# A change to a kernel

A Trainium2 kernel in Tile. Each change is traced through the code before it is run; then its result is given, and at the end why.

## The inputs

From the reference program:

~~~python
D_MODEL = 1024
BATCH = 1
SEQ = 512
DEPTH = 2
DEC_BATCH = 8
DEC_SEQ = 1
PAST_LEN = 2048
PAGE_SIZE = 128
W_A = D_MODEL // 2
A_GROUP_DIM = 128
G_A = W_A // A_GROUP_DIM
CHUNK = 128
W_B = D_MODEL - W_A
HD_B = 64
H_B = W_B // HD_B
DIL_PATTERNS = ((128, 1), (512, 4), (2048, 16))
WIN_MAX = max(w for w, _ in DIL_PATTERNS)
ATT_BLOCK = 128
N_IN_EVEN = 2 * W_A + 3 * W_B
D_RNN = D_MODEL
RG_BLOCK = 128
RG_HEADS = D_RNN // RG_BLOCK
RG_CONV = 4
RG_C = 8.0
D_FF = 2816
FFN_CONV = 3
N_EVEN = (DEPTH + 1) // 2
N_ODD = DEPTH // 2
EPS = 1e-6
NEG_INF = -1e30
kernel_name = 'hybrid_sgu_dilattn_rglru_convffn_step'
_first_inputs = setup_inputs
_narrow_inputs = setup_inputs
~~~

The reference program's inputs, by name, type and shape:

~~~text
x_prompt: float32 [1, 512, 1024]
x_sample: float32 [8, 1, 1024]
cache_win_k: float32 [1, 8, 2048, 8, 64]
cache_win_v: float32 [1, 8, 2048, 8, 64]
state_rglru_conv: float32 [1, 8, 3, 1024]
state_rglru_h: float32 [1, 8, 1024]
state_ffn_conv: float32 [2, 8, 2, 5632]
c_prompt: float32 [1, 1024]
c_sample: float32 [8, 1024]
w_ada: float32 [2, 1024, 6144]
b_ada: float32 [2, 6144]
w_in_even: float32 [1, 1024, 2560]
ln_v_g: float32 [1, 512]
ln_v_b: float32 [1, 512]
w_sgu: float32 [1, 4, 128, 128]
b_sgu: float32 [1, 4, 128]
w_out_even: float32 [1, 1024, 1024]
w_in_odd: float32 [1, 1024, 2048]
rg_conv_w: float32 [1, 4, 1024]
rg_conv_b: float32 [1, 1024]
rg_w_a: float32 [1, 8, 128, 128]
rg_b_a: float32 [1, 1024]
rg_w_x: float32 [1, 8, 128, 128]
rg_b_x: float32 [1, 1024]
rg_lambda: float32 [1, 1024]
w_out_odd: float32 [1, 1024, 1024]
ffn_w_up: float32 [2, 1024, 5632]
ffn_conv_w: float32 [2, 3, 5632]
ffn_conv_b: float32 [2, 5632]
ffn_w_down: float32 [2, 2816, 1024]
final_g: float32 [1024]
~~~

## The kernel

This version passes the check below. Parts that the changes do not touch are left out, as marked.

~~~python
import math
from contextlib import ExitStack
import concourse.bass as bass
import concourse.tile as tile
from concourse import mybir
from concourse._compat import with_exitstack
F32 = mybir.dt.float32
F32R = mybir.dt.float32r
AF = mybir.ActivationFunctionType
ALU = mybir.AluOpType
AX = mybir.AxisListType
PSUM = bass.MemoryType.PSUM
D = 1024
KD = 8
TP = 512
NS = 8
T = TP + NS
H0 = 256
H1 = T - H0
NF = 44
NPAIR = 22
PAST = 2048
EPS = 1e-6
SCALE = 0.125
ATT_GAP = 3
NHALF = 4
HALF = ((0, H0), (H0, T))
PACK = {}
def _pack_layout():
    off = 0
    for name, n in (("b_ada", 96), ("fcw", 264), ("fcb", 88), ("rcw", 32), ("rcb", 8), ("rba", 8), ("rbx", 8),
                    ("lam", 8), ("h0", 64), ("rst", 192), ("fg", 8), ("w00", 4)):
        PACK[name] = (off, n)
        off += n
    return off
NPACK = _pack_layout()
GROUPS = [(0, 6), (6, 14), (14, 22)]
START = [[0, 1], [2, 3], [4, 5], [6, 7]]
ADA_VECS = [(0, v) for v in (2, 3, 4, 5)] + [(1, v) for v in range(6)]
@with_exitstack
def kernel_body(ctx: ExitStack, tc: tile.TileContext, I: dict, O: dict):
    nc = tc.nc
    cp = ctx.enter_context(tc.tile_pool(name="cp", bufs=1))
    wp = ctx.enter_context(tc.tile_pool(name="wp", bufs=1))
    bp = ctx.enter_context(tc.tile_pool(name="bp", bufs=37))
    sp = ctx.enter_context(tc.tile_pool(name="sp", bufs=2))
# ... lines 47 to 49 left out
    def psum_pools(wide, narrow):
        if psum["ctx"] is not None:
            psum["ctx"].close()
        c = psum["ctx"] = ExitStack()
        n = f"{wide}{narrow}"
        psum["mm"] = c.enter_context(tc.tile_pool(name="pm" + n, bufs=wide, space=PSUM))
        psum["ps"] = c.enter_context(tc.tile_pool(name="pq" + n, bufs=narrow, space=PSUM))
        psum["wide"] = wide
    psum_pools(2, 4)
    uid = [0]
    def nm(s):
        uid[0] += 1
        return f"{s}_{uid[0]}"
    def slot(s, dt=F32):
        return bp.tile([128, T], dt, name=nm(s), tag="b")
    def bank(s="ps"):
        return psum["ps"].tile([128, 512], F32, name=nm(s), tag="ps")
    def acc_tile(s="mm"):
        return psum["mm"].tile([128, 1024], F32, name=nm(s), tag="mm")
    def whole(ps):
        return ps[:, 512 - H0:512 + H1]
    act, vec, pool, pe = nc.scalar, nc.vector, nc.gpsimd, nc.tensor
    ld = nc.sync.dma_start
    st = nc.gpsimd.dma_start
    def stt(out, in0, s, in1, op0, op1):
        vec.scalar_tensor_tensor(out, in0, s, in1, op0=op0, op1=op1)
# ... lines 76 to 78 left out
        def __init__(self, gen, delay):
            self.gen, self.wake, self.done = gen, clock[0] + delay, False
    def spawn(gen, delay=0):
        t = Task(gen, delay)
        tasks.append(t)
        return t
    def tick():
        clock[0] += 1
        for t in list(tasks):
            if t.wake <= clock[0]:
                try:
                    t.wake = clock[0] + (next(t.gen) or 1)
                except StopIteration:
                    t.done = True
                    tasks.remove(t)
    def finish(*ts):
        while any(not t.done for t in ts):
            tick()
    cT = cp.tile([128, 8, 9], F32, name="cT")
    ld(cT, I["cT"])
    warm = cp.tile([128, 512], F32, name="warm")
# ... lines 100 to 103 left out
    pk = cp.tile([128, NPACK], F32, name="pk")
    def P(name, *dims):
        o, n = PACK[name]
        a = pk[:, o:o + n]
        if len(dims) == 2:
            return a.rearrange("p (a b) -> p a b", a=dims[0])
        if len(dims) == 3:
            return a.rearrange("p (a b c) -> p a b c", a=dims[0], b=dims[1])
        return a
    X = cp.tile([128, KD, T], F32, name="X")
    ident = cp.tile([128, 128], F32, name="ident")
    ones = cp.tile([128, 1], F32, name="ones")
    eps = cp.tile([128, 1], F32, name="eps")
    vec.memset(ones, 1.0)
    vec.memset(eps, EPS)
    cpad = cp.tile([128, KD, 32], F32, name="cpad")
    vec.memset(cpad, 0.0)
    act.activation(cpad[:, :, 0:9], cT, AF.Silu)
    fold = cp.tile([128, 36], F32, name="fold")
    MOD = [cp.tile([128, 6, KD, 9], F32, name=f"mod{l}") for l in range(2)]
    HH = cp.tile([128, KD, T], F32R, name="HH")
    HL = cp.tile([128, KD, T], F32R, name="HL")
    fstage = cp.tile([128, NF, 10], F32, name="fstage")
    fscv = cp.tile([128, NF, NS], F32, name="fscv")
    M_VA, M_UA, M_Q, M_K, M_V = 4, 0, 8, 12, 16
# ... lines 129 to 133 left out
    def ffn_stream(l):
        s = []
        for g, (a, b) in enumerate(GROUPS):
            for i in range(a, b):
                s += [("up", l, i), ("up", l, i + NPAIR)]
            s += [("down", l, g, m) for m in range(8)]
        return s
# ... lines 141 to 151 left out
    EARLY = {i + q for i in heads for q in range(3)}
    OWN = [sum(i not in EARLY for i in range(n)) for n in range(len(stream) + 1)]
    W, SPLIT, LOW = {}, {}, {}
    pos = {"ld": 0, "cp": 0, "use": 0, "sp": 0, "lo": 0, "plan": 0, "rel": 0}
    LOAD_AHEAD, SPLIT_AHEAD, RBUFS, WBUFS, LANDED = 5, 2, 3, 4, 5
    def src(key):
        kind = key[0]
        base = {"in0": 0, "out0": 20, "in1": 28, "out1": 44}
        if kind in base:
            return I["w8"][base[kind] + key[1]], 8
        if kind == "up":
            return I["w8"][52 + 44 * key[1] + key[2]], 8
        if kind == "gates":
            return I["wg"][key[1]], 8
        _, l, g, m = key
        a, b = GROUPS[g]
        return I["wd"][l, m, :, a * 128:b * 128], b - a
    def issue_load():
# ... lines 170 to 173 left out
        t = wp.tile([128, 1024], F32, name=nm("wr"), tag="wr", bufs=RBUFS)
# ... lines 175 to 177 left out
        if stream[i][0] in ("up", "down") and i % 2 == 0 and pos["cp"] < len(copies):
            o, s = copies[pos["cp"]]
            ld(o, s)
            pos["cp"] += 1
    def split_parts(i):
        n = W[i][1] * 128
        if stream[i][0] == "gates":
            return [[(wp.tile([128, 1024], F32R, name=nm("wa"), tag="wa", bufs=4), slice(0, n))] for _ in range(2)]
        if i in EARLY:
            return [[(slot(s, F32R), slice(512 * q, 512 * q + 512)) for q in range(2)] for s in ("eh", "el")]
        return [[(wp.tile([128, 1024], F32R, name=nm(s), tag=s, bufs=WBUFS), slice(0, n))] for s in ("wh", "wl")]
    def split_high():
        i = pos["sp"]
        t = W[i][0]
        SPLIT[i] = h, l = split_parts(i)
        for d, c in h:
            act.activation(d[:, 0:c.stop - c.start], t[:, c], AF.Copy)
        pos["sp"] += 1
    def split_low():
        i = pos["lo"]
        t = W.pop(i)[0]
        for (h, c), (l, _) in zip(*SPLIT[i]):
            w = c.stop - c.start
            vec.tensor_tensor(l[:, :w], t[:, c], h[:, :w].bitcast(F32), op=ALU.subtract)
        pos["lo"] += 1
    def issue_split(i):
        while pos["lo"] <= i:
            if pos["sp"] == pos["lo"]:
                while pos["ld"] <= pos["sp"]:
                    issue_load()
                split_high()
            split_low()
    def split_task(i):
        yield 1
        fill_loads()
        while (i not in EARLY and OWN[i] >= OWN[pos["rel"]] + WBUFS or pos["lo"] < i
               or (stream[i][0] == "gates" and not ada_rest.done)):
            yield 1
        while i not in W or i >= pos["sp"] and clock[0] < W[i][2] + LANDED:
            if pos["lo"] > i:
                return
# ... lines 219 to 225 left out
    def fill_loads():
        while pos["ld"] < min(pos["use"] + LOAD_AHEAD, pos["lo"] + RBUFS, len(stream)):
            issue_load()
    def used(n):
        pos["rel"] += n
    def weights():
        i = pos["use"]
        issue_split(i)
        pos["use"] += 1
        pos["plan"] = max(pos["plan"], pos["lo"])
        while pos["plan"] <= min(i + (SPLIT_AHEAD if pos["plan"] not in EARLY else 3), len(stream) - 1):
            spawn(split_task(pos["plan"]))
            pos["plan"] += 1
        return SPLIT.pop(i)
    def mm3(outs, wh, wl, kk, hi, lo, start, stop, lo_last=False):
        terms = ((wh, hi), (wl, hi), (wh, lo)) if lo_last else ((wh, hi), (wh, lo), (wl, hi))
        for n, (w, x) in enumerate(terms):
            c = slice(kk * 128, kk * 128 + 128)
            for t_, s in w:
                if s.start <= c.start < s.stop:
                    v = t_[:, c.start - s.start:c.stop - s.start]
            for o, t in outs:
                pe.matmul(o, v, x[:, t], start=start and n == 0, stop=stop and n == 2)
    T0, T1 = slice(0, H0), slice(H0, T)
    def both(ps):
        return [(ps[:, 512 - H0:512], T0), (ps[:, 512:512 + H1], T1)]
    def proj(his, los, order=None, n=8):
        wh, wl = weights()
        ps = acc_tile()
        ks = order or list(range(n))
        for i, k in enumerate(ks):
            mm3(both(ps), wh, wl, k, his[k], los[k], i == 0, i == len(ks) - 1)
            if i == len(ks) - 1:
                used(1)
            tick()
        return ps
    def proj2(his, los, order=None, n=8, first=None):
        w = weights(), weights()
        p = acc_tile(), acc_tile()
        ks = order or list(range(n))
        for i, q in pair_order(n):
            mm3(both(p[q]), w[q][0], w[q][1], ks[i], his[ks[i]], los[ks[i]], i == 0, i == n - 1)
            if i == n - 1:
                used(1)
                if q == 0:
                    first(p[0])
            tick()
        return p
    def pair_order(n):
        seq = [(0, 0), (1, 0), (0, 1), (1, 1)]
        for i in range(2, n - 2):
            seq += [(i, 0), (i, 1)]
        return seq + [(n - 2, 0), (n - 1, 0), (n - 2, 1), (n - 1, 1)]
    def proj_halves(his, los, ready, done):
# ... lines 280 to 283 left out
        for h in range(2):
            if h:
                ready()
            for i, (k, q) in enumerate(seq):
                mm3([both(p[q])[h]], w[q][0], w[q][1], k, his[k], los[k], k == 0, k == KD - 1)
                if h and k == KD - 1:
# ... lines 290 to 296 left out
    def ada_l0_done():
        return ada_l0[0].done
    ada_q = []
    ada_pos = [0]
    def ada_load_start(g):
        n = 256 * len(START[g])
        c = 512 // n
        r = sum(4 * len(js) for js in START[:g])
        ts = []
        for i in range(KD // c):
            t = slot("wa0")
            ld(t[:, 0:512], I["wada0"][r + i])
            ts += [t[:, n * q:n * q + n] for q in range(c)]
        ada_q.append(ts)
    def mod_add(o, src_, l, v, js):
        n = len(range(KD)[js])
        bb = P("b_ada", 2, 6, 8)[:, l, v, js].unsqueeze(2).to_broadcast([128, n, 9])
        stt(o, src_, 1.0 if v in (1, 4) else 0.0, bb, ALU.add, ALU.add)
    def ada_start(g):
        ts = ada_q.pop(0)
        js, n = START[g], len(START[g])
        ps = bank("ada")
        for k in range(KD):
            for c in range(2 * n):
                pe.matmul(ps[32 * c:32 * c + 32, 0:128], cpad[:, k, :], ts[k][:, 128 * c:128 * c + 128],
                          start=k == 0, stop=k == KD - 1)
            if k == 3:
                yield
        r = 64 * n
        ev = sp.tile([128, 512], F32, name=nm("adae"), tag="adae", bufs=1)
        act.activation(ev[0:r, 0:128], ps[0:r, 0:128], AF.Copy)
        yield
        pt = bank("adat")
        pe.matmul(pt[:, 0:18 * n], ev[0:r, 0:128], fold[0:r, 0:18 * n], start=True, stop=True)
        ptv = pt[:, 0:18 * n].rearrange("p (c r) -> p c r", c=2 * n)
        for v in (1, 0):
            s = slice(js[0], js[-1] + 1)
            mod_add(MOD[0][:, v, s, :], ptv[:, v * n:v * n + n, :], 0, v, s)
    def ada_load(n, k):
        t = wp.tile([128, 1024], F32, name=nm("wa"), tag="wa", bufs=4)
        st(t, I["wada"][n, k])
        return t
    def ada_vec(n, gap, lead):
        l, v = ADA_VECS[n]
        ps = bank("ada")
        ts = [ada_load(n, k) for k in range(4)]
        yield lead
        for k in range(KD):
            t = ts.pop(0)
            for c in range(4):
                pe.matmul(ps[32 * c:32 * c + 32, 0:256], cpad[:, k, :], t[:, 256 * c:256 * c + 256],
                          start=k == 0, stop=k == KD - 1)
            if k + 4 < KD:
                ts.append(ada_load(n, k + 4))
            if k % 2:
                yield gap
        ev = sp.tile([128, 512], F32, name=nm("adae"), tag="adae", bufs=1)
        act.activation(ev[:, 0:256], ps[:, 0:256], AF.Copy)
        yield 2
        pt = bank("adat")
        for h in range(2):
            pe.matmul(pt[:, 36 * h:36 * h + 36], ev[:, 128 * h:128 * h + 128], fold, start=True, stop=True)
        for h in range(2):
            ptv = pt[:, 36 * h:36 * h + 36].rearrange("p (c r) -> p c r", c=4)
            mod_add(MOD[l][:, v, h:KD:2, :], ptv, l, v, slice(h, KD, 2))
        ada_pos[0] += 1
    def ada_seq(ns, gap, lead=None):
        for n in ns:
            yield from ada_vec(n, gap, lead or gap)
            yield 1
    def ada_half(n, k):
        ts = []
        for h in range(2):
            t = slot("wa")
            st(t[:, 0:512], I["wada"][n, k][:, 512 * h:512 * h + 512])
            ts.append(t[:, 0:512])
        return ts
    def ada_pairs(ns, gap):
        def load(n, k):
            if k % 2:
                return [ada_half(n + e, k) for e in range(2)]
            ts = [ada_load(n + e, k) for e in range(2)]
            return [[t[:, 0:512], t[:, 512:1024]] for t in ts]
        for n in ns:
            ps = bank("ada")
            ts = [load(n, k) for k in range(4)]
            yield gap
            for k in range(KD):
                t = ts.pop(0)
                for e in range(2):
                    for h in range(2):
                        c = 64 * e + 32 * h
                        pe.matmul(ps[c:c + 32, :], cpad[:, k, :], t[e][h], start=k == 0, stop=k == KD - 1)
                if k + 4 < KD:
                    ts.append(load(n, k + 4))
                if k % 2:
                    yield gap
            ev = sp.tile([128, 512], F32, name=nm("adae"), tag="adae", bufs=1)
            act.activation(ev, ps, AF.Copy)
            yield 2
            pt = bank("adat")
            for h in range(4):
                pe.matmul(pt[:, 36 * h:36 * h + 36], ev[:, 128 * h:128 * h + 128], fold, start=True, stop=True)
            for e in range(2):
                l, v = ADA_VECS[n + e]
                for h in range(4):
                    ptv = pt[:, 36 * h + 18 * e:36 * h + 18 * e + 18].rearrange("p (c r) -> p c r", c=2)
                    mod_add(MOD[l][:, v, h:KD:4, :], ptv, l, v, slice(h, KD, 4))
            yield 1
    ssq_t = {}
    def ssq(k, t0=0, t1=T):
        ssq_add()
        if k == 0:
            ssq_t["t"] = slot("ssq")
        t = ssq_t["t"]
        q = t if k == 0 else slot("sq")
        act.activation(q[:, t0:t1], X[:, k, t0:t1], AF.Square)
        if k:
            ssq_t["late"] = (t[:, t0:t1], q[:, t0:t1])
    def ssq_add():
        late = ssq_t.pop("late", None)
        if late is not None:
            vec.tensor_tensor(late[0], late[0], late[1], op=ALU.add)
    def rstd_half(half, d1, d2, work=None):
        t = ssq_t["t"]
        ssq_add()
        yield d1
        ps = bank("ssq")
        starts = [HALF[half][0], HALF[half][0] + 128] + ([T - 128] if half else [])
        n = len(starts)
        sd = sp.tile([128, 4], F32, name=nm("sd"), tag="sd")
        for c, o in enumerate(starts):
            pe.matmul(ps[:, c:c + 1], t[:, o:o + 128], ones, start=True, stop=True)
        act.activation(sd[:, 0:n], ps[:, 0:n], AF.Sqrt, bias=eps, scale=1.0 / D)
        if work is not None:
            work()
        vec.reciprocal(sd[:, 0:n], sd[:, 0:n])
        yield d2
        rb = bank("rb")
        for c, o in enumerate(starts):
            o -= HALF[half][0]
            pe.transpose(rb[:, o:o + 128], sd[:, c:c + 1].to_broadcast([128, 128]), ident)
        return rb
    def h_tiles(l, which, half, rb, ks, gap, low=None):
        vsh, vsc = (0, 1) if which == 0 else (3, 4)
        M = MOD[l]
        a = HALF[half][0]
        s = slice(a, a + 256)
        late = None
        for k in list(ks) + [None]:
            if k is not None:
                t = slot("nt")
                stt(t[:, 0:256], X[:, k, s], M[:, vsc, k, 0:1], rb[:, 0:256], ALU.mult, ALU.mult)
                act.activation(HH[:, k, s], t[:, 0:256], AF.Identity, bias=M[:, vsh, k, 0:1])
            if low is not None:
                low()
                low = None
            if late is not None:
                q, u = late
                stt(HL[:, q, s], u[:, 0:256], M[:, vsh, q, 0:1], HH[:, q, s].bitcast(F32), ALU.add, ALU.subtract)
            late = (k, t)
            if gap and k is not None and k != ks[-1]:
                yield gap
    def h_sample_scale(l, which, ks=slice(0, KD)):
        M, v = MOD[l], (1, 4)[which]
        n = len(range(KD)[ks])
        t = sp.tile([128, KD, NS], F32, name=nm("t8"), tag="t8")[:, 0:n]
        vec.tensor_tensor(t, X[:, ks, TP:T], M[:, v, ks, 1:9], op=ALU.mult)
        return t
    def h_sample(l, which, t, rb, ks=slice(0, KD)):
        M, v = MOD[l], (0, 3)[which]
        n = len(range(KD)[ks])
        vec.tensor_tensor(t, t, rb[:, 256:256 + NS].unsqueeze(1).to_broadcast([128, n, NS]), op=ALU.mult)
        vec.tensor_tensor(t, t, M[:, v, ks, 1:9], op=ALU.add)
        act.activation(HH[:, ks, TP:T], t, AF.Copy)
        return lambda: vec.tensor_tensor(HL[:, ks, TP:T], t, HH[:, ks, TP:T].bitcast(F32), op=ALU.subtract)
    def norm_half(l, which, half):
        t8 = h_sample_scale(l, which) if half else None
        rb = yield from rstd_half(half, 5, 2)
        low = h_sample(l, which, t8, rb) if half else None
        yield from h_tiles(l, which, half, rb, range(KD), 1, low)
    def resid(src_, l, vg, m, t0, t1):
        M = MOD[l]
        p1 = min(t1, TP)
        if t1 > TP:
            t = sp.tile([128, NS], F32, name=nm("r8"), tag="r8")
            vec.tensor_tensor(t, src_[:, p1 - t0:t1 - t0], M[:, vg, m, 1:9], op=ALU.mult)
        stt(X[:, m, t0:p1], src_[:, 0:p1 - t0], M[:, vg, m, 0:1], X[:, m, t0:p1], ALU.mult, ALU.add)
        if t1 > TP:
            vec.tensor_tensor(X[:, m, TP:T], X[:, m, TP:T], t, op=ALU.add)
    def out_plain(his, los, l, vg, n):
        p = proj2(his, los, None, n, lambda p0: resid(whole(p0), l, vg, 0, 0, T))[1]
        for m in range(1, 8):
            if m > 1:
                p = proj(his, los, None, n)
            resid(whole(p), l, vg, m, 0, T)
    def out_final(his, los, l, vg, n, order, norm):
        def early(p0):
            resid(whole(p0), l, vg, 0, 0, T)
            ssq(0)
# ... lines 497 to 505 left out
        ks = order or list(range(n))
# ... lines 507 to 526 left out
    def act_preload(f):
        act.preload_act_table(f)
    def split_to(v, name):
        h, l = slot(name + "h", F32R), slot(name + "l", F32R)
        act.activation(h, v, AF.Copy)
        vec.tensor_tensor(l, v, h.bitcast(F32), op=ALU.subtract)
        return h, l
    def split_late(v, name):
        h, l = slot(name + "h", F32R), slot(name + "l", F32R)
        act.activation(h, v, AF.Copy)
        yield 1
        vec.tensor_tensor(l, v, h.bitcast(F32), op=ALU.subtract)
        return h, l
    def ffn_prep(l):
        w = P("fcw", 2, 3, NF)[:, l]
        s0, s1, tmp = (slot("fst")[:, 0:NF * NS].rearrange("p (f b) -> p f b", f=NF) for _ in range(3))
        st(s0, I["fst"][l, :, 0])
        st(s1, I["fst"][l, :, 1])
        yield 8
        st(O["fst"][l], s1)
        vec.tensor_tensor(fscv, s0, w[:, 0, :].unsqueeze(2).to_broadcast([128, NF, NS]), op=ALU.mult)
        vec.tensor_tensor(tmp, s1, w[:, 1, :].unsqueeze(2).to_broadcast([128, NF, NS]), op=ALU.mult)
        vec.tensor_tensor(fscv, fscv, tmp, op=ALU.add)
    def ffn_conv(l, f, ps):
        w = P("fcw", 2, 3, NF)[:, l]
        b = P("fcb", 2, NF)[:, l]
        raw, y = slot("fraw"), slot("fy")
        act.activation(raw, whole(ps), AF.Copy)
        act.activation(y, whole(ps), AF.Identity, bias=b[:, f:f + 1], scale=w[:, 2, f:f + 1])
        yield 1
        stt(y[:, 1:TP], raw[:, 0:TP - 1], w[:, 1, f:f + 1], y[:, 1:TP], ALU.mult, ALU.add)
        stt(y[:, 2:TP], raw[:, 0:TP - 2], w[:, 0, f:f + 1], y[:, 2:TP], ALU.mult, ALU.add)
        vec.tensor_tensor(y[:, TP:T], y[:, TP:T], fscv[:, f, :], op=ALU.add)
        act.activation(fstage[:, f, :], raw[:, TP - 2:T], AF.Copy)
        return y
    def conv_task(l, f, ps, box):
        box.append((yield from ffn_conv(l, f, ps)))
    def glu_task(l, i, pb, box, G, last):
        yb = yield from ffn_conv(l, i + NPAIR, pb)
        s = slot("fs")
        act.activation(s, box[0], AF.Silu)
        if not last:
            yield 1
        vec.tensor_tensor(s, s, yb, op=ALU.mult)
        if last:
            G[i] = split_to(s, "g")
        else:
            yield 1
            G[i] = yield from split_late(s, "g")
    def ffn(l, ready, norm, before_last=None):
        for g, (a, b) in enumerate(GROUPS):
            G, ts = {}, []
            boxes = {}
            tiles = [(i, s) for i in range(a, b) for s in range(2)]
            def evac(i, s, ps):
                if s == 0:
                    spawn(conv_task(l, i, ps, boxes.setdefault(i, [])))
                else:
                    ts.append(spawn(glu_task(l, i, ps, boxes[i], G, i == b - 1)))
            ahead = proj_halves(*Hs, ready, lambda q, ps: evac(*tiles[q], ps)) if a == 0 else 0
            for i, s in tiles[ahead:]:
                evac(i, s, proj(*Hs))
            his, los = LazyList(G, ts, a, 0), LazyList(G, ts, a, 1)
            if g < len(GROUPS) - 1:
                out_plain(his, los, l, 5, b - a)
            else:
                if before_last is not None:
                    before_last()
                t = out_final(his, los, l, 5, b - a, None, norm)
                st(O["fup"][l], fstage)
                return t
    class LazyList:
        def __init__(self, G, ts, a, w):
            self.G, self.ts, self.a, self.w = G, ts, a, w
        def __getitem__(self, k):
            finish(self.ts[k])
            return self.G[self.a + k][self.w]
    def mixer_even(trip, norm):
        qb = [slot("qb")[:, 0:512].rearrange("p (j b r) -> p j b r", j=2, b=NS) for _ in range(2)]
        knew = cp.tile([128, 4, NS], F32, name="knew")
# ... lines 607 to 617 left out
        def v_evac(regions):
            t = slot("vraw")
            for ps, a, b in regions:
                act.activation(t[:, a:b], ps, AF.Copy)
            st(O["vT"][:, len(vraw), :], t)
            vraw.append(t)
# ... lines 624 to 637 left out
        CH, CL = [None] * 8, [None] * 8
        for j in range(4, 8):
            CH[j], CL[j] = slot("ch", F32R), slot("cl", F32R)
        def softmax_rows(s, n, mx):
            vec.tensor_reduce(mx[:, 0:1], s[:, :n], axis=AX.X, op=ALU.max, negate=True)
            act.activation(s[:, :n], s[:, :n], AF.Exp, bias=mx[:, 0:1], scale=1.0, accum_out=mx[:, 1:2])
        def att_pair(j, i, q, k):
            n = 128 * (i + 1)
            m = slice(128 * i, 128 * i + 128)
            rows = (slice(0, 64), slice(64, 128))
            ps = [bank("qk") for _ in range(2)]
            terms = ((0, 0),) if i == 0 else ((1, 1), (1, 2), (2, 1))
            for e, (a, b) in enumerate(terms):
                for h, r in enumerate(rows):
                    pe.matmul(ps[h][:, :n], q[a][r, m], k[b][r, 0:n], start=e == 0, stop=e == len(terms) - 1)
            yield 1
            S, MX = [], []
            for h in range(2):
                s = slot("s")
                mx = sp.tile([128, 2], F32, name=nm("mx"), tag="mx", bufs=6)
# ... lines 658 to 668 left out
            PT = []
            for s in S:
# ... lines 671 to 673 left out
                t = slot("pt")
                act.activation(t[:, :n], pt[:, :n], AF.Copy)
                PT.append(t)
                yield 1
# ... lines 678 to 681 left out
            for b in range(i + 1):
                for hh in range(2):
                    f = 128 * j + 64 * hh
                    pe.matmul(po[64 * hh:64 * hh + 64, 0:128], VT[b][:, f:f + 64],
                              PT[hh][:, 128 * b:128 * b + 128], start=b == 0, stop=b == i)
            c = slice(128 * i, 128 * i + 128)
            act.activation(CH[4 + j][:, c], po[:, 0:128], AF.Copy)
            vec.tensor_tensor(CL[4 + j][:, c], po[:, 0:128], CH[4 + j][:, c].bitcast(F32), op=ALU.subtract)
        qk = {}
        def att_task():
            units = []
            for j in range(4):
                while j not in qk:
                    yield 1
                for i in (3, 2, 1, 0):
                    units.append(spawn(att_pair(j, i, *qk[j])))
                    yield 2 * ATT_GAP + 1 if i == 3 else 2 * ATT_GAP
            while not all(u.done for u in units):
                yield 1
        def qk_evac(j, kind, regions):
            t = slot(kind)
            for ps, a, b in regions:
                act.activation(t[:, a:b], ps, AF.Copy, scale=SCALE if kind == "q" else 1.0)
            if kind == "q":
                vec.tensor_copy(qb[j // 2][0:64, j % 2, :, 2 * j], t[0:64, TP:T])
                vec.tensor_copy(qb[j // 2][64:128, j % 2, :, 2 * j + 1], t[64:128, TP:T])
            else:
                st(O["kT"][:, j, :], t)
                vec.tensor_copy(knew[:, j, :], t[:, TP:T])
            return t, *split_to(t, kind)
# ... lines 712 to 714 left out
        bo = cp.tile([128, 4, NS], F32, name="bo")
        hmask = slot("hmask")[:, 0:512]
        st(hmask, I["hmask"])
        sel = cp.tile([128, 4], F32, name="sel")
        st(sel, I["sel"])
        dmask = cp.tile([NS, 2, 128], F32, name="dmask")
# ... lines 721 to 724 left out
        def fetch(n=2):
            for _ in range(n):
                if len(got) < len(order_):
                    a, q, x, hb = key = order_[len(got)]
                    t = wp.tile([128, 2, 512], F32, name=nm("sg"), tag="wa", bufs=4)
                    if a == "k":
                        st(t[:, :, 0:384], I["kg"][q, x, :, 2 * hb:2 * hb + 2, :])
                    else:
                        st(t, I["vg"][q, x, :, 2 * hb:2 * hb + 2, :])
                    got[key] = t
        probs = {}
        def sample_scores(qd):
# ... lines 737 to 750 left out
            s = slot("ss")
            act.activation(s[:, 0:385], ps[:, 0:385], AF.Copy)
            probs[qd] = s
        def sample_soft(qd):
# ... lines 755 to 758 left out
            mx = sp.tile([128, 2], F32, name=nm("mx"), tag="mx", bufs=6)
# ... lines 760 to 765 left out
            for p in range(3):
                pe.transpose(pt[:, 128 * p:128 * p + 128], s[:, 128 * p:128 * p + 128], ident)
            pe.transpose(pt[0:NS, 384:512], s[:, 384:385].to_broadcast([128, NS]), ident)
            pts = slot("pts")
            act.activation(pts[:, 0:384], pt[:, 0:384], AF.Copy)
            pns = sp.tile([NS, 128], F32, name=nm("pns"), tag="pns")
            vec.tensor_tensor(pns, pt[0:NS, 384:512], dmask[:, qd, :], op=ALU.mult)
# ... lines 773 to 778 left out
                    pe.matmul(po[32 * c:32 * c + 32, :], pts[:, 128 * p + 32 * c:128 * p + 32 * c + 32],
                              got["v", qd, p, c // 2][:, c % 2, :], start=p == 0, stop=False)
                fetch()
                if p < 2:
                    yield 4
            for c in range(4):
                pe.matmul(po[32 * c:32 * c + 32, :], pns[:, 32 * c:32 * c + 32], vnew, start=False, stop=True)
            om = slot("om")
            yield 1
            vec.tensor_tensor(om[:, 0:512], po, hmask, op=ALU.mult)
            probs[qd] = om
        def sample_out(qd):
            om = probs[qd]
            pf = bank("sf")
            for j in range(4):
                pe.matmul(pf[:, 4 * j:4 * j + 4], om[:, 128 * j:128 * j + 128], sel, start=True, stop=True)
            vec.tensor_copy(bo[:, :, 4 * qd:4 * qd + 4], pf[:, 0:16].rearrange("p (j c) -> p j c", j=4))
        def sample_task():
            while not ada_t.done:
                yield 1
            fetch(4)
            while 3 not in qk:
                yield 1
            yield 1
            yield from sample_scores(0)
            s0 = spawn(sample_soft(0))
            yield 3
            yield from sample_scores(1)
            s1 = spawn(sample_soft(1))
            while not s0.done:
                yield 1
            yield 3
            yield from sample_values(0)
            while not s1.done:
                yield 1
            yield 3
            sample_out(0)
            yield from sample_values(1)
            yield 3
            sample_out(1)
            yield 1
            c = slice(TP, T)
            for j in range(4):
                act.activation(CH[4 + j][:, c], bo[:, j, :], AF.Copy)
            for j in range(4):
                vec.tensor_tensor(CL[4 + j][:, c], bo[:, j, :], CH[4 + j][:, c].bitcast(F32), op=ALU.subtract)
        smp = spawn(sample_task())
        def ada_more():
            while not smp.done:
                yield 1
            yield from ada_seq([1], 3)
            yield from ada_seq([2], 4)
        ada_l0.append(spawn(ada_more()))
        for _ in range(3):
            v_evac([(whole(proj(*Hs)), 0, T)])
        spawn(v_task())
        for j in range(1, 4):
            qk[j] = [qk_evac(j, kind, [(whole(proj(*Hs)), 0, T)]) for kind in "qk"]
        va = []
        for j in range(4):
            ps = proj(*Hs)
            t = slot("va")
            act.activation(t, whole(ps), AF.Copy)
            va.append(t)
        vas = slot("vas")[0:NS, 0:512]
        wsg = slot("wsg")[:, 0:512].rearrange("p (g t) -> p g t", g=4)
        bsg = slot("bsg")[:, 0:512].rearrange("p (g t) -> p g t", g=4)
        lng, lnb = slot("lng")[:, 0:512], slot("lnb")[:, 0:512]
        tri = cp.tile([128, 128], F32, name="tri")
        st(tri, I["tri"])
        st(wsg, I["wsg"])
        st(bsg, I["bsg"])
        st(lng, I["lng"].unsqueeze(0).to_broadcast([128, 512]))
        st(lnb, I["lnb"].unsqueeze(0).to_broadcast([128, 512]))
        MIX = []
        def sgu_task():
            for t in va:
                act.activation(t, t, AF.Gelu_apprx_tanh)
            yield 1
            vec.tensor_tensor(wsg, wsg, tri.unsqueeze(1).to_broadcast([128, 4, 128]), op=ALU.mult)
            yield 1
            tiles = []
            mv = sp.tile([128, 5, 2], F32, name="lnmv", tag="lnmv", bufs=1)
            rs = sp.tile([128, 5], F32, name="lnrs", tag="lnrs", bufs=1)
            ex = sp.tile([128, 5], F32, name="lnex", tag="lnex", bufs=1)
            vec.memset(mv, 1.0)
            vec.memset(ex, -0.5)
            for s in range(5):
                p = bank("vat")
                for j in range(4):
                    if s < 4:
                        pe.transpose(p[:, 128 * j:128 * j + 128], va[j][:, 128 * s:128 * s + 128], ident)
                    else:
                        pe.transpose(p[0:NS, 128 * j:128 * j + 128], va[j][:, TP:T], ident)
                r = 128 if s < 4 else NS
                t = slot("vatok")[:, 0:512] if s < 4 else vas
                act.activation(t, p[0:r, :], AF.Copy)
                tiles.append((t, r))
                bs = sp.tile([128, 6], F32, name=nm("bs"), tag="bs")
                vec.bn_stats(bs[0:r], t)
                vec.bn_aggr(mv[0:r, s, :], bs[0:r])
                yield 3
            vec.tensor_scalar(rs, mv[:, :, 1], EPS, None, op0=ALU.add)
            pool.tensor_tensor(rs, rs, ex, op=ALU.pow)
            yield 5
            for s, (t, r) in enumerate(tiles):
                vec.tensor_scalar(t, t, mv[0:r, s, 0:1], rs[0:r, s:s + 1], op0=ALU.subtract, op1=ALU.mult)
                vec.tensor_tensor(t, t, lng[0:r], op=ALU.mult)
                vec.tensor_tensor(t, t, lnb[0:r], op=ALU.add)
                yield 2
            st(O["cvs"], vas)
            yield 2
            pv8 = bank("vas")
            for g in range(4):
                pe.transpose(pv8[:, NS * g:NS * g + NS], vas[:, 128 * g:128 * g + 128], ident[0:NS, 0:NS])
            for g in range(4):
                p = bank("mix")
                for n in range(4):
                    pe.matmul(p[:, 128 * n:128 * n + 128], tiles[n][0][:, 128 * g:128 * g + 128], wsg[:, g, :], start=True, stop=True)
                t = slot("mix")
                vec.tensor_tensor(t[:, 0:TP].rearrange("p (n t) -> p n t", n=4), p.rearrange("p (n t) -> p n t", n=4),
                                  bsg[:, g, :].unsqueeze(1).to_broadcast([128, 4, 128]), op=ALU.add)
                vec.tensor_scalar(t[:, TP:T], pv8[:, NS * g:NS * g + NS], P("w00")[:, g:g + 1], bsg[:, g, 0:1],
                                  op0=ALU.mult, op1=ALU.add)
                MIX.append(t)
                yield 2
        spawn(sgu_task(), 1)
        U = []
        def u_task(j, t):
            while len(MIX) <= j:
                yield 1
            while not att.done:
                yield 1
            act.activation(t, t, AF.Gelu_apprx_tanh)
            yield 1
            vec.tensor_tensor(t, t, MIX[j], op=ALU.mult)
            yield 1
            CH[j], CL[j] = split_to(t, "c")
        for j in range(4):
            ps = proj(*Hs)
            t = slot("ua")
            act.activation(t, whole(ps), AF.Copy)
            U.append(spawn(u_task(j, t), 1))
        finish(att)
# ... lines 923 to 925 left out
            def __init__(self, c):
                self.c = c
            def __getitem__(self, k):
                finish(U[k] if k < 4 else smp)
                return self.c[k]
        def norm_after(h):
            while ada_pos[0] < 3:
                yield 1
            yield from norm(h)
        return out_final(Cat(CH), Cat(CL), 0, 2, 8, order, norm_after)
    gw = []
    def gate_weights():
        finish(ada_rest)
        gw.extend([weights(), weights()])
        used(2)
# ... lines 941 to 943 left out
    scv = cp.tile([128, 8, NS], F32, name="scv")
    tmp = cp.tile([128, 8, NS], F32, name="scvt")
    stage = cp.tile([128, 8, 11], F32, name="rstage")
    hstage = cp.tile([128, 8, 9], F32, name="hstage")
    sq = cp.tile([128, 6, 8], F32, name="spq")
    sp8 = cp.tile([128, 3, 8], F32, name="sp8")
    def rg_prep():
        yield 1
        st(O["rst"], rst[:, :, 1:3, :])
        for i in range(3):
            o = scv if i == 0 else tmp
            vec.tensor_tensor(o, rst[:, :, i, :], cw[:, i, :].unsqueeze(2).to_broadcast([128, 8, NS]), op=ALU.mult)
            if i:
                vec.tensor_tensor(scv, scv, tmp, op=ALU.add)
# ... lines 958 to 961 left out
        vec.tensor_tensor(s, s, lam, op=ALU.min)
        act.activation(e, s, AF.Exp)
        yield 4
        vec.tensor_scalar(s, e, 2.0, None, op0=ALU.add)
        vec.reciprocal(s, s)
        vec.tensor_tensor(s, s, e, op=ALU.mult)
        vec.tensor_tensor(z2, s, s, op=ALU.mult)
        N = 10
# ... lines 970 to 974 left out
        vec.tensor_tensor(acc, acc, s, op=ALU.mult)
        vec.tensor_tensor(acc, acc, mneg, op=ALU.add)
# ... lines 977 to 979 left out
    def mixer_odd(ready, norm):
        XC, XS, R, IX, TT, HS = ([None] * 8 for _ in range(6))
        def x_task(j, ps):
            raw, y = slot("xr"), slot("xc")
            act.activation(raw, whole(ps), AF.Copy)
            act.activation(y, whole(ps), AF.Identity, bias=cb[:, j:j + 1], scale=cw[:, 3, j:j + 1])
            yield 1
            for d in (1, 2, 3):
                stt(y[:, d:TP], raw[:, 0:TP - d], cw[:, 3 - d, j:j + 1], y[:, d:TP], ALU.mult, ALU.add)
            vec.tensor_tensor(y[:, TP:T], y[:, TP:T], scv[:, j, :], op=ALU.add)
            act.activation(stage[:, j, :], raw[:, TP - 3:T], AF.Copy)
            yield 6
            XC[j] = y
            XS[j] = split_to(y, "xs")
        def gate_evac(j, w, ps):
# ... lines 995 to 1002 left out
            else:
                yield 1
                vec.tensor_tensor(t, t, XC[j], op=ALU.mult)
                IX[j] = t
        ts = []
        gts = []
        busy, hold, gate_next = set(), [], [0]
        rec_done = []
        def gates(j):
            while hold or not ts[j].done or clock[0] < gate_next[0]:
                yield 1
            gate_next[0] = clock[0] + 3
# ... lines 1015 to 1025 left out
        def rec_task(js):
            while not all(j in gts or j in busy for j in js):
                yield 1
            hold.append(js)
# ... lines 1030 to 1053 left out
                yield 3
            yield 24
            for j in js:
                act.activation(hstage[:, j, :], HS[j][:, TP - 1:T], AF.Copy)
            if js[-1] == 7:
                st(O["rxr"], stage)
                st(O["rh"], hstage)
        def x_evac(j, ps):
            ts.append(spawn(x_task(j, ps)))
            if j:
                spawn(gates(j - 1), 16 if j < 4 else 6)
        for j in range(proj_halves(*Hs, ready, x_evac), 8):
            x_evac(j, proj(*Hs))
            if j == 4:
                spawn(rec_task(range(0, 4)))
        spawn(rec_task(range(4, 8)))
        spawn(ffn_prep(1), 8)
        Y = [None] * 8
        ys = []
        def y_task(j, ps):
            t = slot("gate")
            if len(rec_done) < 2:
                act.activation(t, whole(ps), AF.Copy)
                while len(rec_done) < 2:
                    yield 1
                act.activation(t, t, AF.Gelu_apprx_tanh)
            else:
                act.activation(t, whole(ps), AF.Gelu_apprx_tanh)
            while HS[j] is None:
                yield 1
            yield 1
            vec.tensor_tensor(t, t, HS[j], op=ALU.mult)
            yield 4
            Y[j] = yield from split_late(t, "y")
        for j in range(8):
            ys.append(spawn(y_task(j, proj(*Hs))))
            if j == 0:
                spawn(gates(7), 3)
        class YL:
            def __init__(self, w):
                self.w = w
            def __getitem__(self, k):
                finish(ys[k])
                return Y[k][self.w]
        return out_final(YL(0), YL(1), 1, 2, 8, None, norm)
    xin = I["xT"]
    for k in range(0, KD, 2):
        ld(X[:, k:k + 2, :], xin[:, k:k + 2, :])
    ld(ident, I["ident"])
    ld(fold, I["fold"])
    ld(P("b_ada"), I["pack"][:, 0:PACK["b_ada"][1]])
    issue_load()
    ada_load_start(0)
# ... lines 1107 to 1116 left out
    sd0 = cp.tile([128, 5], F32, name="sd0")
    rsb = slot("rsb")
    def h_start(g):
        yield from ada_start(g)
        js = slice(START[g][0], START[g][-1] + 1)
        t8 = h_sample_scale(0, 0, js)
        M, c = MOD[0], slice(0, TP)
        ts = []
        for n, k in enumerate(START[g]):
            t = slot("nt")
            stt(t[:, c], X[:, k, c], M[:, 1, k, 0:1], rsb[:, c], ALU.mult, ALU.mult)
            act.activation(HH[:, k, c], t[:, c], AF.Identity, bias=M[:, 0, k, 0:1])
            if n == 0:
                low = h_sample(0, 0, t8, rsb[:, 256:T], js)
            ts.append((k, t))
        if g == 0:
            yield
        for n, (k, t) in enumerate(ts):
            stt(HL[:, k, c], t[:, c], M[:, 0, k, 0:1], HH[:, k, c].bitcast(F32), ALU.add, ALU.subtract)
            if n == 0:
                low()
    hs = [h_start(g) for g in range(4)]
    def step(g):
        next(hs[g], None)
    pss = bank("ssq")
    for c, o in enumerate(blocks):
        pe.matmul(pss[:, c:c + 1], ssq_t["t"][:, o:o + 128], ones, start=True, stop=True)
    act.activation(sd0, pss[:, 0:5], AF.Sqrt, bias=eps, scale=1.0 / D)
    vec.reciprocal(sd0, sd0)
    step(0)
    rb, rb8 = bank("rb"), bank("rb8")
    for c in range(5):
        pe.transpose(rb[:, 128 * c:128 * c + 128] if c < 4 else rb8[:, 0:128], sd0[:, c:c + 1].to_broadcast([128, 128]), ident)
    vec.tensor_copy(rsb[:, 0:TP], rb)
    vec.tensor_copy(rsb[:, TP:T], rb8[:, 128 - NS:128])
    step(0)
# ... lines 1153 to 1160 left out
    trip = [acc_tile(), acc_tile(), (bank("tr0"), bank("tr1"))]
    regs = [both(trip[0]), both(trip[1]), [(trip[2][0][:, 0:H0], T0), (trip[2][1][:, 0:H1], T1)]]
    def part(i, k):
        mm3(regs[i], ws[i][0], ws[i][1], k, Hs[0][k], Hs[1][k], k == 0, k == KD - 1, True)
# ... lines 1165 to 1174 left out
    for g in (1, 2):
# ... lines 1176 to 1184 left out
        if g == 2:
            ld(pk[:, PACK["b_ada"][1]:], I["pack"][:, PACK["b_ada"][1]:])
            for _ in range(2):
                issue_load()
# ... lines 1189 to 1193 left out
    def norm_of(l, which):
        return lambda h: norm_half(l, which, h)
    def after(t):
        return lambda: finish(t)
    trip_regions = [[(whole(trip[0]), 0, T)], [(whole(trip[1]), 0, T)],
                    [(trip[2][0][:, 0:H0], 0, H0), (trip[2][1][:, 0:H1], H0, T)]]
    t = mixer_even(trip_regions, norm_of(0, 1))
    def ada_rest_task():
        yield from ada_seq([3], 6, 24)
        yield from ada_pairs(range(4, 10, 2), 24)
    ada_rest = spawn(ada_rest_task())
    spawn(rg_prep(), 40)
    t = ffn(0, after(t), norm_of(1, 0), gate_weights)
    t = mixer_odd(after(t), norm_of(1, 1))
    fg = P("fg")
    def final(h):
        a, b = HALF[h]
        n = b - a
        done = 4 if h else 0
        def scale(k0, k1, t0, t1):
            for k in range(k0, k1):
                act.activation(X[:, k, t0:t1], X[:, k, t0:t1], AF.Copy, scale=fg[:, k:k + 1])
        scale(done, 6, a, b)
        rb = yield from rstd_half(h, 0 if h else 2, 0 if h else 2, lambda: scale(6, KD, a, b))
        rs = slot("rs")[:, 0:n]
        act.activation(rs, rb[:, 0:n], AF.Copy)
        pool.tensor_tensor(X[:, 6:8, a:b], X[:, 6:8, a:b], rs.unsqueeze(1).to_broadcast([128, 2, n]), op=ALU.mult)
        for i, k in enumerate((0, 2, 4)):
            vec.tensor_tensor(X[:, k:k + 2, a:b], X[:, k:k + 2, a:b],
                              rb[:, 0:n].unsqueeze(1).to_broadcast([128, 2, n]), op=ALU.mult)
            (act.dma_start if i == 1 else ld)(O["yT"][:, k:k + 2, a:b], X[:, k:k + 2, a:b])
        act.dma_start(O["yT"][:, 6:8, a:b], X[:, 6:8, a:b])
        if not h:
            scale(0, 4, H0, T)
    t = ffn(1, after(t), final)
    finish(t)
    while pos["cp"] < len(copies):
        o, s = copies[pos["cp"]]
        ld(o, s)
        pos["cp"] += 1
OUT_SHAPES = {
    "yT": (128, KD, T), "kT": (128, 4, T), "vT": (128, 4, T), "ck": (NS, PAST - 1, 512), "cv": (NS, PAST - 1, 512),
    "cvs": (NS, 512), "rst": (128, 8, 2, NS), "rxr": (128, 8, 11), "rh": (128, 8, 9),
    "fst": (2, 128, NF, NS), "fup": (2, 128, NF, 10),
}
def _layout(inputs):
    import numpy as np
    def f(n):
        return np.asarray(inputs[n])
    def tiles(w):
        k, m = w.shape
        return w.reshape(k // 128, 128, m // 128, 128).transpose(2, 1, 0, 3).reshape(m // 128, 128, k)
    a = {}
    x = np.concatenate([f("x_prompt")[0], f("x_sample")[:, 0]], 0)
    a["xT"] = np.ascontiguousarray(x.reshape(T, KD, 128).transpose(2, 1, 0))
    a["w8"] = np.concatenate([tiles(f("w_in_even")[0]), tiles(f("w_out_even")[0]), tiles(f("w_in_odd")[0]),
                              tiles(f("w_out_odd")[0]), tiles(f("ffn_w_up")[0]), tiles(f("ffn_w_up")[1])], 0)
    a["wd"] = np.stack([tiles(f("ffn_w_down")[l]) for l in range(2)], 0)
    a["wg"] = np.stack([f("rg_w_a")[0].transpose(1, 0, 2).reshape(128, 1024),
                        f("rg_w_x")[0].transpose(1, 0, 2).reshape(128, 1024)], 0)
    wada = f("w_ada")
    start = []
    for js in START:
        w = np.concatenate([wada[0][:, v * D + js[0] * 128:v * D + js[-1] * 128 + 128] for v in (0, 1)], 1)
        c = 512 // w.shape[1]
        start.append(w.reshape(KD // c, c, 128, w.shape[1]).transpose(0, 2, 1, 3).reshape(KD // c, 128, 512))
    a["wada0"] = np.concatenate(start, 0)
    a["wada"] = np.stack([wada[l][:, v * D:v * D + D].reshape(KD, 128, D) for l, v in ADA_VECS], 0)
    parts = {
# ... lines 1263 to 1274 left out
    }
    a["cT"] = np.ascontiguousarray(np.concatenate([f("c_prompt"), f("c_sample")], 0).reshape(9, 8, 128).transpose(2, 1, 0))
    pack = np.zeros((128, NPACK), np.float32)
    for n, (o, w) in PACK.items():
# ... lines 1279 to 1283 left out
    a["lng"], a["lnb"] = np.ascontiguousarray(f("ln_v_g")[0]), np.ascontiguousarray(f("ln_v_b")[0])
    ck, cv = f("cache_win_k")[0].reshape(NS, PAST, 512), f("cache_win_v")[0].reshape(NS, PAST, 512)
    a["ck"], a["cv"] = np.ascontiguousarray(ck), np.ascontiguousarray(cv)
    kg = np.zeros((2, 4, 128, 4, 384), np.float32)
    vg = np.zeros((2, 3, 128, 4, 512), np.float32)
    for p, d in enumerate((1, 4, 16)):
        rows = PAST - d * np.arange(1, 129)
        kk = ck[:, rows].reshape(2, 4, 128, 4, 128)
        kg[..., 128 * p:128 * p + 128] = kk.transpose(0, 3, 4, 1, 2)
        vg[:, p] = cv[:, rows].reshape(2, 4, 128, 512).transpose(0, 2, 1, 3)
    a["kg"], a["vg"] = kg, vg
    a["ident"] = np.eye(128, dtype=np.float32)
# ... lines 1296 to 1305 left out
    a["amask"] = am
    h = np.arange(128) % 32
    a["hmask"] = (h[:, None] == (np.arange(512) // 64)[None, :]).astype(np.float32)
    a["sel"] = ((np.arange(128) // 32)[:, None] == np.arange(4)[None, :]).astype(np.float32)
    b = 4 * np.arange(2)[:, None] + (np.arange(128) // 32)[None, :]
    a["dmask"] = (np.arange(8)[:, None, None] == b[None]).astype(np.float32)
    return a
def kernel(**inputs):
    import numpy as np
    import concourse.bacc as _bacc
    from concourse.bass_utils import run_bass_kernel_spmd as _run
    arrays = _layout(inputs)
    nc = _bacc.Bacc("TRN2", target_bir_lowering=False, num_devices=1)
    ins = {n: nc.dram_tensor("in_" + n, v.shape, F32, kind="ExternalInput").ap() for n, v in arrays.items()}
    outs = {n: nc.dram_tensor("out_" + n, s, F32, kind="ExternalOutput").ap() for n, s in OUT_SHAPES.items()}
    with tile.TileContext(nc) as tc:
        kernel_body(tc, ins, outs)
    r = _run(nc, [{"in_" + n: v for n, v in arrays.items()}], core_ids=[0])
    o = {n: r.results[0]["out_" + n] for n in OUT_SHAPES}
    def tok(t, n):
        return np.ascontiguousarray(t.transpose(2, 1, 0).reshape(t.shape[2], n * 128))
    y = tok(o["yT"], 8)
    k, v = tok(o["kT"], 4), tok(o["vT"], 4)
    H = (8, 64)
    def cache(c, new):
        return np.ascontiguousarray(np.concatenate([c, new[TP:, None, :]], 1).reshape(1, NS, PAST, *H))
    fup = o["fup"].transpose(0, 3, 2, 1).reshape(2, 10, NF * 128)
    f1 = o["fst"].transpose(0, 3, 2, 1).reshape(2, NS, NF * 128)
    ffn_p = np.ascontiguousarray(fup[:, None, 0:2])
    ffn_s = np.ascontiguousarray(np.stack([f1, fup[:, 2:]], 2))
    rx = o["rxr"].transpose(2, 1, 0).reshape(11, D)
    r1 = o["rst"].transpose(3, 2, 1, 0).reshape(NS, 2, D)
    rh = o["rh"].transpose(2, 1, 0).reshape(9, D)
    return (
        np.ascontiguousarray(y[None, :TP]), np.ascontiguousarray(y[TP:, None]),
        np.ascontiguousarray(k[:TP].reshape(1, 1, TP, *H)), np.ascontiguousarray(v[:TP].reshape(1, 1, TP, *H)),
        np.ascontiguousarray(rx[None, None, :3]), np.ascontiguousarray(rh[None, :1]), ffn_p,
        np.ascontiguousarray(o["cvs"].reshape(1, NS, 1, 512)), cache(o["ck"], k), cache(o["cv"], v),
        np.ascontiguousarray(np.concatenate([r1, rx[3:, None]], 1)[None]), np.ascontiguousarray(rh[None, 1:]), ffn_s,
    )
~~~

## The check

Each version is built for the chip and then run in the instruction-level simulator with its race detector on. The run must end, and the outputs must be finite and agree with the reference within bounds. A version can fail by a data race, a semaphore race, a deadlock, NaN or inf, wrong values, a read of memory that it has not written, or a refusal by the build. The simulator fills memory that was never written with NaN and refuses most reads of bytes that still belong to an earlier tile. Tile gives a tile its slot at its first write; tiles of one tag take their slots in the order in which the code first writes them, while other ready work may be reordered; a deadlock over slots is found when the kernel is built. The race detector takes semaphore waits and drains, with what follows from them, as order. Queue order serves between TensorE's matmuls and transposes, except in the row-tile case below; on another engine it does not order a compute instruction's write after an earlier compute instruction's read, whatever the distance. It also counts as data races, when nothing orders them, two engines on one PSUM bank and 32-partition quadrant, reads included; two matmuls from different row tiles of one tiling mode into one bank and quadrant; and two Pool instructions in which different Q7 cores both read or both write the same 16 partitions, the cores being counted from each operand's start partition. A wait on an engine's compute instruction covers its earlier compute instructions. Most reads of SBUF or PSUM bytes last written under another tensor's name are refused, padding included.

## Change 1, to the kernel above

~~~diff
--- before.py
+++ after.py
@@ -336,10 +336,11 @@
         t = wp.tile([128, 1024], F32, name=nm("wa"), tag="wa", bufs=4)
         st(t, I["wada"][n, k])
         return t
+    ada_first = {}
     def ada_vec(n, gap, lead):
         l, v = ADA_VECS[n]
         ps = bank("ada")
-        ts = [ada_load(n, k) for k in range(4)]
+        ts = ada_first.pop(n, None) or [ada_load(n, k) for k in range(4)]
         yield lead
         for k in range(KD):
             t = ts.pop(0)
@@ -797,6 +798,7 @@
             while not ada_t.done:
                 yield 1
             fetch(4)
+            ada_first[1] = [ada_load(1, k) for k in range(4)]
             while 3 not in qk:
                 yield 1
             yield 1
@@ -877,10 +879,10 @@
                 bs = sp.tile([128, 6], F32, name=nm("bs"), tag="bs")
                 vec.bn_stats(bs[0:r], t)
                 vec.bn_aggr(mv[0:r, s, :], bs[0:r])
-                yield 3
+                yield 3 if s < 2 else 2
             vec.tensor_scalar(rs, mv[:, :, 1], EPS, None, op0=ALU.add)
             pool.tensor_tensor(rs, rs, ex, op=ALU.pow)
-            yield 5
+            yield 3
             for s, (t, r) in enumerate(tiles):
                 vec.tensor_scalar(t, t, mv[0:r, s, 0:1], rs[0:r, s:s + 1], op0=ALU.subtract, op1=ALU.mult)
                 vec.tensor_tensor(t, t, lng[0:r], op=ALU.mult)
@@ -1072,7 +1074,9 @@
         ys = []
         def y_task(j, ps):
             t = slot("gate")
+            late = 1
             if len(rec_done) < 2:
+                late += 2 * j
                 act.activation(t, whole(ps), AF.Copy)
                 while len(rec_done) < 2:
                     yield 1
@@ -1081,7 +1085,7 @@
                 act.activation(t, whole(ps), AF.Gelu_apprx_tanh)
             while HS[j] is None:
                 yield 1
-            yield 1
+            yield late
             vec.tensor_tensor(t, t, HS[j], op=ALU.mult)
             yield 4
             Y[j] = yield from split_late(t, "y")
@@ -1215,14 +1219,15 @@
                 act.activation(X[:, k, t0:t1], X[:, k, t0:t1], AF.Copy, scale=fg[:, k:k + 1])
         scale(done, 6, a, b)
         rb = yield from rstd_half(h, 0 if h else 2, 0 if h else 2, lambda: scale(6, KD, a, b))
-        rs = slot("rs")[:, 0:n]
-        act.activation(rs, rb[:, 0:n], AF.Copy)
-        pool.tensor_tensor(X[:, 6:8, a:b], X[:, 6:8, a:b], rs.unsqueeze(1).to_broadcast([128, 2, n]), op=ALU.mult)
-        for i, k in enumerate((0, 2, 4)):
-            vec.tensor_tensor(X[:, k:k + 2, a:b], X[:, k:k + 2, a:b],
-                              rb[:, 0:n].unsqueeze(1).to_broadcast([128, 2, n]), op=ALU.mult)
-            (act.dma_start if i == 1 else ld)(O["yT"][:, k:k + 2, a:b], X[:, k:k + 2, a:b])
-        act.dma_start(O["yT"][:, 6:8, a:b], X[:, 6:8, a:b])
+        dst = O["y%d" % h]
+        for k in range(0, KD, 2):
+            out = wp.tile([128, 1024], F32, name=nm("wa"), tag="wa", bufs=4)[:, 0:2 * n].rearrange("p (k t) -> p k t", k=2)
+            for e in ((0, 1), (1, 2)) if k == 0 else ((0, 2),):
+                c = slice(*e)
+                ks = slice(k + e[0], k + e[1])
+                vec.tensor_tensor(out[:, c, :], X[:, ks, a:b],
+                                  rb[:, 0:n].unsqueeze(1).to_broadcast([128, e[1] - e[0], n]), op=ALU.mult)
+                (act.dma_start if e[0] or k in (4,) else ld)(dst[:, ks, :], out[:, c, :])
         if not h:
             scale(0, 4, H0, T)
     t = ffn(1, after(t), final)
@@ -1232,7 +1237,7 @@
         ld(o, s)
         pos["cp"] += 1
 OUT_SHAPES = {
-    "yT": (128, KD, T), "kT": (128, 4, T), "vT": (128, 4, T), "ck": (NS, PAST - 1, 512), "cv": (NS, PAST - 1, 512),
+    "y0": (128, KD, H0), "y1": (128, KD, H1), "kT": (128, 4, T), "vT": (128, 4, T), "ck": (NS, PAST - 1, 512), "cv": (NS, PAST - 1, 512),
     "cvs": (NS, 512), "rst": (128, 8, 2, NS), "rxr": (128, 8, 11), "rh": (128, 8, 9),
     "fst": (2, 128, NF, NS), "fup": (2, 128, NF, 10),
 }
@@ -1324,7 +1329,7 @@
     o = {n: r.results[0]["out_" + n] for n in OUT_SHAPES}
     def tok(t, n):
         return np.ascontiguousarray(t.transpose(2, 1, 0).reshape(t.shape[2], n * 128))
-    y = tok(o["yT"], 8)
+    y = tok(np.concatenate([o["y0"], o["y1"]], 2), 8)
     k, v = tok(o["kT"], 4), tok(o["vT"], 4)
     H = (8, 64)
     def cache(c, new):
~~~

### Trace

1. The diff, in order.
 - `ada_vec`: takes its first four tiles from a new dict `ada_first` if key n is present. Tag "wa" of `wp`, 4 slots.
 - `sample_task`: after `fetch(4)`, four `ada_load(1, k)` calls, k = 0..3. Tag "wa", Pool-queue DMAs.
 - `sgu_task`: two yields shortened, no buffer touched.
 - `y_task`: the wait before the multiply becomes `late`, 1 or 1 + 2j. Tag "b" tiles live longer.
 - `final`: `rs` in tag "b" and the Pool multiply go; the product lands in new "wa" tiles, and DMAs leave from them to `O["y0"]` or `O["y1"]`.
 - `OUT_SHAPES` and `kernel`: "yT" becomes "y0" (128, 8, 256) and "y1" (128, 8, 264), joined on axis 2.

2. The users of tag "wa" around hunk 2. `fetch` makes `wp.tile([128, 2, 512], F32, name=nm("sg"), tag="wa", bufs=4)` and writes it at once with `st`. `ada_load` makes `wp.tile([128, 1024], ..., tag="wa", bufs=4)` and writes it at once. So both kinds share the same four slots, and code order of the DMAs is the order of first writes.

3. How many "sg" tiles exist. `sample_values` reads `got["v", qd, p, c // 2]` with qd in 0..1, p in 0..2, c // 2 in 0..1, which is 12 distinct "v" keys. The "k" source has shape (2, 4, 128, 4, 384), and `fetch` also serves "k" keys. The definition of `order_` is left out, but it holds at least the 12 "v" keys, and `fetch(4)` issues four tiles. Even if those four were all "v", at least eight remain for later `fetch()` calls; one such call is printed inside `sample_values`.

4. Slots by hand for the new order. `sample_task` first waits for `ada_t.done`, so the earlier ada tiles have their readers in the code.
 - `fetch(4)`: sg0..sg3 take slots 0..3.
 - `ada_load(1, 0..3)`: A0..A3 are next in the tag. Each needs the release of one of sg0..sg3, that is, the sample reads of those tiles.
 - Next `fetch` call: sg4 follows A3 in tag order. It needs a slot, and when its turn comes all four hold A0..A3.
 So sg4 can be written only after some A tile is released.

5. Who releases A0? Question: can its readers run before sg4 is needed? The only readers are in `ada_vec(1, ...)`: `pe.matmul(ps[32 * c:32 * c + 32, 0:256], cpad[:, k, :], t[:, 256 * c:...])`, reached through `ts = ada_first.pop(n, None) or ...`. That generator is started by `ada_more`, which begins `while not smp.done: yield 1` and then `yield from ada_seq([1], 3)`. So these matmuls are emitted after the whole sample task, including `sample_values(0)` and `sample_values(1)`.

6. Could the scheduler lift those matmuls ahead of the sample work, since other ready work may be reordered? The operands `cpad` and A0 would be ready. The output is `ps = bank("ada")`, tag "ps" of the PSUM pool. Tiles of that tag are first written in code order. Before it come the sample's own banks, among them `pf = bank("sf")` in `sample_out(0)` and `sample_out(1)`. `pf` of `sample_out(1)` has as its first write the matmul of `om`, which is `probs[qd]` from `sample_values(1)`. That `om` is formed from `po`, whose accumulation reads all six "v" tiles of qd = 1. At least two of those six lie beyond the first four fetched, so they come after A3 in tag order.

7. Closing the chain. The later "sg" tile waits for a slot held by A0..A3. A0 is released by the ada matmul. The ada matmul writes `bank("ada")`, which may be first written only after `pf` of `sample_out(1)`. `pf` needs `om`, which needs `po`, which needs the later "sg" tiles. That is a cycle, whatever order the scheduler chooses for ready work. In the earlier version A0..A3 were created inside `ada_vec`, behind every "sg" tile, so no edge ran back. Left-out lines of `sample_scores` could add fetches, but these too follow the new loads: the printed statement order is `fetch(4)`, the ada loads, then the yields and `sample_scores(0)`.

8. Would other tasks break in on "wa" and free a slot? "gates" splits use the tag, but `split_task` holds them until `ada_rest.done`, later still. The A tiles have no other reader. Nothing outside the cycle frees one of the four slots.

9. Hunk 3. The yields only move emission; `rs` is still made by the Vector add, then the Pool `pow`, then read by the Vector. Tile orders these by dependency, so no value changes.

10. Hunk 4. With `len(rec_done) < 2` at j = 7, `late` is 15. `finish(ys[k])` ticks until done, so `Y[k]` exists when read. The "b" tiles t live longer; part of the surroundings is left out, so a total of 37 slots cannot be formed here.

11. Hunk 5. `out` for half 1 uses 2·264 = 528 of 1024 columns; half 0 uses 512. Each product reads X from SBUF and `rb` from PSUM, one PSUM tensor input, which the Trainium skill's PSUM page allows for VectorE. For k = 0 the tile is written in two parts [0:1] and [1:2], each stored by its own DMA. Every column stored is written first under the same name. X columns 6..7 are scaled by the `work` callback before `rb` is used, as before. Eight tiles through four slots are released by their stores; no reader comes later.

12. Hunk 6. y0 has 256 columns and y1 264; concatenated they give 520 = T, and `tok` uses `t.shape[2]`. This closes.

13. Weighing. The later hunks show no fault in the printed lines. The early ada loads hold all four "wa" slots until work that comes after the sample task, while the sample task needs further "wa" tiles. The cycle is present on every schedule and is met while slots are assigned, before any simulation. The forecast is a deadlock over slots found when the kernel is built.

Verdict before the run: it deadlocks (chance of passing: 3 in 100).

### Result

The version deadlocked.

~~~text
DeadlockException: Deadlock detected!
Tile wr_334_1890 (needed by I-1891, InstDMACopy from kernel.py::175) is waiting for a slot of tag 'wr' of pool 'wp' (bufs=3); all of that tag's slots are held by wr_262_1507, wr_282_1613, wr_309_1739.
Tile sg_297_1692 (needed by I-1693, InstDMACopy from kernel.py::732) is waiting for a slot of tag 'wa' of pool 'wp' (bufs=4); all of that tag's slots are held by wa_214_1239, wa_215_1241, wa_216_1243, wa_217_1245.
If the tiles on a line above must be live at the same time, raise bufs= for their tag or give some of them another tag.
  line 1326, in kernel: with tile.TileContext(nc) as tc:
~~~

## Trying a fix

Steps 4 to 7 hold: sg_297_1692 needs a slot of tag wa, and the four holders, wa_214_1239 to wa_217_1245, are the early ada_load(1, k) tiles. The wr line is likely a consequence. The early loads must follow the last sg tile in tag order.

~~~diff
--- before.py
+++ after.py
@@ -734,4 +734,6 @@
                         st(t, I["vg"][q, x, :, 2 * hb:2 * hb + 2, :])
                     got[key] = t
+            if len(got) == len(order_) and 1 not in ada_first:
+                ada_first[1] = [ada_load(1, k) for k in range(4)]
         probs = {}
         def sample_scores(qd):
@@ -799,5 +801,4 @@
                 yield 1
             fetch(4)
-            ada_first[1] = [ada_load(1, k) for k in range(4)]
             while 3 not in qk:
                 yield 1
~~~

The four loads now come right after the last key of order_, before the sample task ends, so they wait only for sample reads and no sg tile waits for them. The later readers in ada_vec then free all four slots. The guard makes one set only. The remaining risk is a fault this deadlock hid: longer lives in tag b from late, the wa tiles in final, or a separate cycle over wr. Chance of passing: 85 in 100.

The patched version passed the check.

The run confirms that the four loads can be issued ahead of `ada_vec` once every sample tile has been fetched, and that no further fault was hidden; the patched version was not run on a chip. The patch cures the fault and gives up only part of the lead, since the loads no longer follow `fetch(4)`. That the 'wr' wait was a consequence fits the pass, but rests on left-out lines. No hunk was tested alone.

## Why change 1 failed

The rule that decides the case comes from the stated check: tiles of one tag are first written in code order, while other ready work may be reordered. A tile whose reader must wait for a task may therefore not hold a slot which that task needs for a later tile of the tag. Here the reader must wait because its `bank("ada")` is first written after `pf` of `sample_out(1)`, and both share one PSUM tag. Before the change, the `ada_load(1, k)` calls ran inside `ada_vec`, behind every fetch, and that order protected the shared tag.

On a chip. The build stops while the instructions are being ordered, so no program exists and nothing reaches a chip.

The trace in hindsight. Step 7 decided it, closing the chain opened in steps 4 to 6. The counts hold: 12 "v" keys, at least eight left after `fetch(4)`, `late` 15 at j = 7, and 256 + 264 = 520 columns. Steps 3 and 7 touch the left-out `order_` and `sample_scores`, but rest only on the printed keys and statement order; step 4's `ada_t` is likewise left out. Step 10 left the tag "b" total open; the patched version keeps that `y_task` change, and the `final` and `sgu_task` ones, and passes in the simulator.

To carry over. When loads are moved earlier within a slot tag that another task shares, count the slots they hold and ask whether their readers must wait for that task, for example through data or through the order of another tag, while the task still needs further tiles of the same tag.
